# One hybrid layer step: SGU, HGRN and GLA branches plus MLP

A Trainium2 kernel in Tile, and a series of changes to it. Each change is traced through the code, then its result is given.

The kernel runs one layer for 256 prompt tokens and 8 sample tokens: a modulated input projection, three gated branches, an output projection and an MLP. `Stream` loads weight blocks through `raw` and `araw` tiles and splits each into `float32r` high and low parts (`whi`, `wlo`), and `granule` accumulates three products per pair in PSUM. After each granule in `linear`, `background()` advances `now[0]`, pumps the mixer generators held in `Queue`, and lets `slot()` issue queued level and sample products as well as steps of `Rounds`, which builds the modulation vectors. Blocks share the 28 slots of tag `b`, PSUM is divided into `mm`, `sm` and `ada` tiles, and the tracked tile accesses supply the semaphores between engines.

## The inputs

The reference program's inputs, by name, type and shape:

~~~text
x_prompt: float32 [1, 256, 2048]
x_sample: float32 [8, 1, 2048]
state_hgrn: float32 [1, 8, 8, 128, 128]
state_gla: float32 [1, 8, 4, 128, 256]
c_prompt: float32 [1, 2048]
c_sample: float32 [8, 2048]
w_ada: float32 [1, 2048, 12288]
b_ada: float32 [1, 12288]
g_pre_mix: float32 [1, 2048]
g_post_mix: float32 [1, 2048]
g_pre_mlp: float32 [1, 2048]
g_post_mlp: float32 [1, 2048]
w_in: float32 [1, 2048, 15376]
sgu_ln_g: float32 [1, 1024]
sgu_ln_b: float32 [1, 1024]
sgu_w_s: float32 [1, 8, 128, 128]
sgu_b_s: float32 [1, 8, 128]
hg_lb: float32 [1, 1024]
hg_norm_g: float32 [1, 128]
gla_w_up: float32 [1, 16, 512]
gla_b_up: float32 [1, 512]
gla_norm_g: float32 [1, 256]
w_branch: float32 [1, 3, 1024, 2048]
w_out: float32 [1, 2048, 2048]
w_mlp_up: float32 [1, 2048, 8192]
w_mlp_down: float32 [1, 8192, 2048]
~~~

## The kernel

This version passes the check below. Parts that the changes do not touch are left out, as marked.

~~~python
from contextlib import ExitStack
import concourse.bass as bass
import concourse.tile as tile
from concourse import mybir
from concourse._compat import with_exitstack
F32 = mybir.dt.float32
F32R = mybir.dt.float32r
I32 = mybir.dt.int32
AF = mybir.ActivationFunctionType
ALU = mybir.AluOpType
PSUM = bass.MemoryType.PSUM
DRAM = bass.MemoryType.DRAM
P = 128
D = 2048
KT = D // P
NP = 256
NS = 8
NT = NP + NS
NC = 1 + NS
BW = 1024
FF = 8192
EPS = 1e-6
GLA_TAU = 16.0
GLA_SCALE = 128.0 ** -0.5
LEVELS = (16, 8, 4, 2, 1)
KC = 4
CW = 256
RAW_BUFS = 4
ADA_RAW = 2
SPLIT_BUFS = 6
NBLK = 28
CHUNKS = (2, 2, 4, 4, 4)
LOAD_AT = (
# ... lines 34 to 39 left out
RATES = ((1.8, 0.5), (1.6, 0.5), (1.25, 0.5), (1.0, 0.5))
ST_BUFS = 4
VB_BUFS = 2
N_PRE = 6
PRE_AT = (2, 3, 4)
ADA_BATCH = (4, 8)
ADA_LEAD = 3
PAIRED = 72
LOAD_AHEAD = 5
SPLIT_AHEAD = 2
N_BRANCH = 3
READY = object()
SLOT_WAIT = 4
HELD_OWED = 1.0
LEVELS_HELD = 3
FETCHED = 3
AGE = 2
ADA_LAND = 4
@with_exitstack
def hybrid_step_kernel(
    ctx: ExitStack,
    tc: tile.TileContext,
    x_prompt, x_sample, state_hgrn, state_gla, c_prompt, c_sample, w_ada, b_ada,
    g_pre_mix, g_post_mix, g_pre_mlp, g_post_mlp, w_in, sgu_ln_g, sgu_ln_b, sgu_w_s,
    sgu_b_s, hg_lb, hg_norm_g, gla_w_up, gla_b_up, gla_norm_g, w_branch, w_out,
    w_mlp_up, w_mlp_down, consts, masks,
    y_prompt, y_sample, hgrn_prompt, gla_prompt, hgrn_sample, gla_sample, sgu_v_sample,
):
    nc = tc.nc
    V, S, T = nc.vector, nc.scalar, nc.tensor
    cp = ctx.enter_context(tc.tile_pool(name="cp", bufs=1))
    blkp = ctx.enter_context(tc.tile_pool(name="blkp", bufs=NBLK))
    rawp = ctx.enter_context(tc.tile_pool(name="rawp", bufs=RAW_BUFS))
    splp = ctx.enter_context(tc.tile_pool(name="splp", bufs=SPLIT_BUFS))
    tp = ctx.enter_context(tc.tile_pool(name="tp", bufs=2))
    dp = ctx.enter_context(tc.tile_pool(name="dp", bufs=1, space=DRAM))
    pmm = ctx.enter_context(tc.tile_pool(name="pmm", bufs=2, space=PSUM))
    psm = ctx.enter_context(tc.tile_pool(name="psm", bufs=3, space=PSUM))
    pada = ctx.enter_context(tc.tile_pool(name="pada", bufs=1, space=PSUM))
    uid = [0]
    def nm(s):
        uid[0] += 1
        return f"{s}_{uid[0]}"
    def blk(shape=None, dt=F32):
        shape = shape or [P, 4, NT]
        return blkp.tile(shape, dt, tag="b", name=nm("b"))
    def sm(shape=None):
        return psm.tile(shape or [P, 512], F32, tag="sm", name=nm("sm"))
    def tmp(shape, tag, bufs=2):
        return tp.tile(shape, F32, tag=tag, name=nm(tag), bufs=bufs)
    def const(shape, name, dt=F32):
        return cp.tile(shape, dt, tag=name, name=name)
    def mul(o, a, b):
        V.tensor_tensor(o, a, b, op=ALU.mult)
    def add(o, a, b):
        V.tensor_tensor(o, a, b, op=ALU.add)
    def sub(o, a, b):
        V.tensor_tensor(o, a, b, op=ALU.subtract)
    def split(src, hi, lo):
        S.copy(hi, src)
        sub(lo, src, hi.bitcast(F32))
    def apart(v):
        return v.rearrange("p n (r c) -> p n r c", r=2)
    def by_two(v):
        return v.rearrange("p n (c r) -> p n r c", r=2)
    def moving(v):
        return v.rearrange("p (r c) -> p c r", r=2)
    def split_tokens(src, hi, lo, t0=0, t1=NT):
        cs = slice(t0 // 2, t1 // 2)
        split(by_two(src), apart(hi)[:, :, :, cs], apart(lo)[:, :, :, cs])
# ... lines 110 to 116 left out
    def flat128(v):
        return v.rearrange("l (k p) -> (l k) p", p=P)
# ... lines 119 to 146 left out
    def small_vectors():
        ps = sm()
        T.transpose(ps[:, 0:128], st1, ident)
        T.transpose(ps[:, 128:128 + n2], st2[0:n2, :], ident[0:n2, 0:n2])
        V.tensor_copy(vec, ps[:, 0:128 + n2])
        V.tensor_scalar(vec[:, 172:175], vec[:, 172:175], 0.25, None, ALU.mult)
# ... lines 153 to 189 left out
    def rstd_sqrt(ms, scale, out):
        n, w = out.shape
        xx, aa = tmp([P, 16], "sx")[0:n, 0:w], tmp([P, 16], "sa")[0:n, 0:w]
        S.activation(out, ms, AF.Sqrt, scale=scale, bias=eps)
        V.tensor_scalar(xx, ms, scale, EPS, ALU.mult, ALU.add)
        V.reciprocal(out, out)
        mul(aa, out, out)
        V.scalar_tensor_tensor(aa, aa, -0.5, xx, ALU.mult, ALU.mult)
        V.scalar_tensor_tensor(out, aa, 1.5, out, ALU.add, ALU.mult)
    def fold(v, n):
        while n > 1:
            n //= 2
            add(v[:, 0:n, :], v[:, 0:n, :], v[:, n:2 * n, :])
    def sum_partitions(v, w):
        ps = sm([P, w])
        T.matmul(ps, ones, v[:, 0, :], start=True, stop=True)
        return ps
# ... lines 207 to 225 left out
    def transposed(x, k):
        ps = sm([P, 2, NP])
        hf, c0 = k // 8, (k % 8) * P
        for i in range(2):
            for t in range(2):
                T.transpose(ps[:, i, t * P:(t + 1) * P], x[t][hf][:, c0 + i * P:c0 + (i + 1) * P], ident)
        return ps
    def scale_rows(x, r):
        for hf in range(2):
            S.activation(x[0][hf], x[0][hf], AF.Copy, scale=r[:, 0:1])
            V.tensor_scalar(x[1][hf], x[1][hf], r[:, 1:2], None, ALU.mult)
# ... lines 237 to 244 left out
    def x_transposed(k, ps=None):
        if k % 4 == 0:
            xT.append(blk())
        ps = ps or transposed(xt, k)
        dst = xT[k // 4][:, k % 4:k % 4 + 2, 0:NP]
        if k % 4 == 0:
            S.copy(dst, ps)
        else:
            V.tensor_copy(dst, ps)
    mod = const([P, 6 * KT, NC], "mod")
    def ada_step(acc, k, w, n):
        for j in range(4):
            T.matmul(acc[32 * j:32 * j + 32, 0:n], cT[:, k, :], w[:, n * j:n * j + n], start=k == 0, stop=k == KT - 1)
    def ada_am(acc, n):
        am = tmp([P, 512], "gt")
        S.copy(am[:, 0:n], acc[:, 0:n])
        return am
    def ada_rows(am, n):
        ps = sm()
        for i in range(n // P):
            T.transpose(ps[:, i * P:(i + 1) * P], am[:, i * P:(i + 1) * P], ident)
        return ps.rearrange("p (i j c) -> p i j c", i=4, j=4)
    class Rounds:
        def __init__(self):
            self.todo, self.ws, self.done, self.at = [], [], None, 0
            self.pace, self.batch = 5, 1
        def load(self, place=None):
            r, k = self.todo.pop(0)
            ws = []
            for i in range(2):
                if place or self.ws:
                    w = blk([P, 1024])
                else:
                    w = rawp.tile([P, 1024], F32, tag="araw", name=nm("araw"), bufs=ADA_RAW)
                c0 = r * D + i * 1024
                nc.sync.dma_start(w, w_ada[0, k * P:(k + 1) * P, c0:c0 + 1024])
                ws.append(w)
            self.ws.append((r, k, ws))
            self.at = now[0]
        def full(self):
            if not self.ws:
                return False
            left = sum(1 for t in self.todo if t[0] == self.ws[0][0])
            return len(self.ws) >= self.batch or left == 0
        def due(self):
            if self.ws:
                return self.full() and now[0] >= self.at + ADA_LAND
            return self.done is not None and not self.todo and now[0] >= self.at + 2 * ADA_LAND
        def tick(self):
            if self.todo and not self.full() and now[0] >= self.at + self.pace:
                self.load()
        def steps(self, n=None):
            if self.done:
                r, am = self.done
                self.done = None
                rows = ada_rows(am, 512)
                ch = slice(r * KT, (r + 1) * KT)
                add(
                    mod[:, ch, :].rearrange("p (j i) c -> p i j c", i=4),
                    rows[:, :, :, 0:NC],
                    badaT[:, ch].rearrange("p (j i) -> p i j", i=4).unsqueeze(3).to_broadcast([P, 4, 4, NC]),
                )
            n = len(self.ws) if n is None else n
            for r, k, ws in self.ws[:n]:
                if k == 0:
                    self.acc = pada.tile([P, 512], F32, tag="ada", name=nm("ada"))
                for j in range(4):
                    T.matmul(self.acc[32 * j:32 * j + 32, :], cT[:, k, :], ws[j // 2][:, j % 2 * 512:j % 2 * 512 + 512], start=k == 0, stop=k == KT - 1)
                if k == KT - 1:
                    self.done = r, ada_am(self.acc, 512)
            del self.ws[:n]
        def drain(self):
            while self.todo or self.ws or self.done:
                if self.todo and not self.full():
                    self.load()
                else:
                    self.steps()
    rounds = Rounds()
    now = [0]
    class Queue:
        def __init__(self):
            self.g, self.owed, self.held = [], 0.0, None
        def step(self):
# ... lines 328 to 339 left out
        def pump(self, n=1.0):
            self.owed += n
            while self.g and self.owed > 0.0 and (self.held is None or self.held()):
                self.step()
            if not self.g:
                self.owed = 0.0
            if self.held is not None:
                self.owed = min(self.owed, HELD_OWED)
        def drain(self, gen=None):
            while self.g and (gen is None or gen in self.g):
                if self.held is not None and not self.held():
                    now[0] += 1
                    if not self.held():
                        slot()
                        continue
                self.step()
    bg, bs = Queue(), Queue()
    def run(gen):
        for _ in gen:
            pass
    def modulate(dst, src, xs, k0, n, A, B, hi, lo):
        d = dst[:, :, NP:NT]
        Q = nc.gpsimd
# ... lines 363 to 370 left out
    def modulate_first(src, xs, A, B, hi, lo, weights_lo):
        Q = nc.gpsimd
# ... lines 373 to 389 left out
    def load_due():
        while to_load and to_load[0][0] <= step[0]:
            _, part, b = to_load.pop(0)
            part.load(b)
    class First:
        def __init__(self, k0, n):
            self.k0, self.n, self.kn = k0, n, 4 // n
            self.nb = KT // self.kn
            self.w, self.at = {}, {}
        def load(self, b):
            queue = nc.gpsimd if self.k0 else nc.sync
            w = blk([P, self.kn, 2, self.n * P])
            w1 = w_ada[0, :, 0:2 * D].rearrange("k (r c) -> k r c", r=2)
            for i in range(self.kn):
                k = b * self.kn + i
                queue.dma_start(w[:, i], w1[k * P:(k + 1) * P, :, self.k0 * P:(self.k0 + self.n) * P])
            self.w[b] = w.rearrange("p k r c -> p k (r c)")
            self.at[b] = step[0]
        def steps(self, b):
            w = self.w.pop(b)
            if b == 0:
                self.acc = pada.tile([P, 512], F32, tag="ada", name=nm("ada"))
            for i in range(self.kn):
                ada_step(self.acc, b * self.kn + i, w[:, i], self.n * 64)
        def sums(self):
            self.am = ada_am(self.acc, self.n * 64)
# ... lines 416 to 452 left out
    FB = 1024
    NFB = FF // FB
    def blocks(w, k0, nk, c0, width=CW):
        kc = min(nk, 1024 // width)
        return [(w, k0 + kb, kc, c0, width) for kb in range(0, nk, kc)]
    def plan():
# ... lines 459 to 468 left out
        for n in range(N_BRANCH):
            if n:
                g0 = 5120 if n == 1 else 8192
                for s in range(4):
                    out += blocks(win, 0, KT, g0 + s * CW)
            for m in range(8):
                out += blocks(win, 0, KT, 9232 + n * D + m * CW) + blocks(w_branch[0, n], 0, 8, m * CW)
        for m in range(8):
            out += blocks(w_out[0], 0, KT, m * CW)
        gap_at.append(len(out))
        for f in range(NFB + 1):
            if f < NFB:
                if f == 0:
                    out += blocks(w_mlp_up[0], 0, KT, 0, 2 * CW)
                for m in range(0 if f else 2, FB // CW):
                    out += blocks(w_mlp_up[0], 0, KT, f * FB + m * CW)
            if f:
                for m in range(8):
                    out += blocks(w_mlp_down[0], (f - 1) * (FB // P), FB // P, m * CW)
        return out
    class Stream:
        def __init__(self, items):
            self.items, self.raw, self.parts, self.at = items, {}, {}, 0
            self.half_at = None
        def load(self, i):
            w, k, n, c0, width = self.items[i]
            if i < PAIRED and n == 4:
                assert self.items[i + 1][1:4] == (k, n, c0 + width)
                self.raw[i], self.raw[i + 1] = [], []
                spare = i % 6 == 4 and i < PAIRED - 20
                for h in range(2):
                    if spare:
                        t = rawp.tile([P, 2, 2 * width], F32, tag="araw", name=nm("araw"), bufs=ADA_RAW)
                    else:
                        t = rawp.tile([P, 2, 2 * width], F32, tag="raw", name=nm("raw"))
                    r0 = (k + 2 * h) * P
                    nc.sync.dma_start(t, w[r0:r0 + 2 * P, c0:c0 + 2 * width].rearrange("(k p) c -> p k c", p=P))
                    self.raw[i].append(t[:, :, 0:width])
                    self.raw[i + 1].append(t[:, :, width:2 * width])
                return
            if n == 2 and i % 3 == 2:
                t = rawp.tile([P, n, width], F32, tag="araw", name=nm("araw"), bufs=ADA_RAW)
            else:
                t = rawp.tile([P, n, width], F32, tag="raw", name=nm("raw"))
            for h in range(2) if i == 0 else [None]:
                a, b = (0, n) if h is None else (h * n // 2, (h + 1) * n // 2)
                nc.sync.dma_start(t[:, a:b, :], w[(k + a) * P:(k + b) * P, c0:c0 + width].rearrange("(k p) c -> p k c", p=P))
            self.raw[i] = [t[:, 0:n // 2, :], t[:, n // 2:n, :]]
        def half_hi(self, i):
            n, width = self.items[i][2], self.items[i][4]
            hi = splp.tile([P, n // 2, width], F32R, tag="whi", name=nm("whi"))
            lo = splp.tile([P, n // 2, width], F32R, tag="wlo", name=nm("wlo"))
            raw = self.raw[i].pop(0)
            self.last = [S.copy(hi, raw).ins, None]
            self.parts.setdefault(i, []).append((hi, lo))
            def low():
                self.last[1] = V.tensor_tensor(lo, raw, hi.bitcast(F32), op=ALU.subtract).ins
            return low
        def split_half(self, i):
            self.half_hi(i)()
        def split(self, i):
            while self.raw[i]:
                self.split_half(i)
            del self.raw[i]
        def ahead(self):
            if self.at == self.half_at:
                self.split_half(self.at + SPLIT_AHEAD)
                return
            end = len(self.items)
            for i in range(self.at, min(self.at + SPLIT_AHEAD + 1, end)):
                if i not in self.parts or i in self.raw:
                    if i not in self.raw:
                        self.load(i)
                    self.split(i)
            last = self.at + LOAD_AHEAD
            if self.items[min(last + 2, end - 1)][2] == 2:
                last += 2
            for i in range(self.at + SPLIT_AHEAD + 1, min(last + 1, end)):
                if i not in self.raw:
                    self.load(i)
        def next(self):
            self.ahead()
            self.at += 1
            return self.items[self.at - 1], self.parts.pop(self.at - 1)
    stream = []
    def granule(w, k0, n, c0, width, accs, xh, xl, k, first, last, done=None, between=None):
# ... lines 555 to 557 left out
        for acc0, m0 in [(acc, 2 * i) for i, acc in enumerate(accs)]:
            for j in range(n):
                for m in range(m0, min(m0 + 2, width // P)):
                    o = acc0[:, m % 2, 0:NT]
                    a, b = (p[:, j % h, m * P:(m + 1) * P] for p in parts[j // h])
                    T.matmul(o, a, xh(k + j), start=first and j == 0, stop=False)
                    T.matmul(o, a, xl(k + j), start=False, stop=False)
                    T.matmul(o, b, xh(k + j), start=False, stop=last and j == n - 1)
            if done:
                done(acc0)
# ... lines 568 to 570 left out
    def first_granule(accs, done, between):
        item, parts = stream[0].next()
        for j in range(2):
            a, b = (p[:, 0, :] for p in parts[j])
            for i, (w, x) in enumerate(((a, hH(j)), (b, hH(j)), (a, hL(j)))):
                for m in range(4):
                    T.matmul(accs[m // 2][:, m % 2, 0:NT], w[:, m * P:(m + 1) * P], x, start=j == 0 and i == 0, stop=j == 1 and i == 2)
        for acc in accs:
            done(acc)
        between()
        stream[0].ahead()
    levels, samples = [], []
    def slot():
        lv = [x for x in levels if x[0] + AGE <= now[0]][:2]
        sv = [x for x in samples if x[0] + AGE <= now[0]]
        del levels[:len(lv)]
        del samples[:len(sv)]
        if lv:
            pl = sm([P, 2, 8, 32])
            for i, (_, lhs, rhs, _) in enumerate(lv):
                for h in range(4):
                    for hf in range(2):
                        for b in range(4):
                            t0 = hf * P + b * 32
                            T.matmul(pl[32 * b:32 * b + 32, i, 2 * h + hf, :], lhs[:, h, t0:t0 + 32], rhs[:, h, t0:t0 + 32], start=True, stop=True)
        if sv:
            G, qm, os_ = sv[0][1]
            nh = 512 // G.dv
            po = sm([P, G.dv])
            for h in range(4):
                for i, (_, _, b, sts) in enumerate(sv):
                    T.matmul(po[32 * h:32 * h + 32, :], qm[:, h, b, :], sts[h // nh][:, h % nh, :], start=i == 0, stop=i == len(sv) - 1)
        if rounds.due():
            rounds.steps()
        for i, (_, _, _, put) in enumerate(lv):
            put(pl[:, i])
        if sv:
            if sv[0][2] == 0:
                V.tensor_copy(os_, po)
            else:
                add(os_, os_, po)
    later = []
    def background():
        now[0] += 1
        while later and later[0][0] < now[0]:
            later.pop(0)[1]()
        bg.pump(rate[0])
        bs.pump(rate[1])
        wait = max([now[0] + 1 - AGE - x[0] for x in levels + samples] + [0])
        if wait and any(x[1][0].i == 2 for x in samples):
            wait += 2
        if rounds.due() and (wait or now[0] >= rounds.at + rounds.pace) or wait >= SLOT_WAIT:
            slot()
        rounds.tick()
    def new_acc():
        return pmm.tile([P, 2, 512], F32, tag="mm", name=nm("mm"))
    def linear(w, k0, nk, c0, width, xh, xl):
        acc = new_acc()
        kc = min(nk, 1024 // width)
        for kb in range(0, nk, kc):
            granule(w, k0, kc, c0, width, [acc], xh, xl, kb, kb == 0, kb + kc == nk)
            background()
        return acc[:, 0:width // P, 0:NT]
    def tiles(bl):
        return lambda k: moving(bl[k // 4][:, k % 4, :])
    def pair(b, g):
        return b[:, 2 * g:2 * g + 2, :]
    def hH(k):
        return moving(hh[k // 4][:, k % 4, :])
    def hL(k):
        return moving(hl[k // 4][:, k % 4, :])
    win = w_in[0]
    def zin(c0, width=CW):
        return linear(win, 0, KT, c0, width, hH, hL)
    uT, vF = [blk(), blk()], [blk(), blk()]
    HQ, HF, HI = ([blk(), blk()] for _ in range(3))
# ... lines 647 to 657 left out
    def const_a(src):
        consts_a.append(blk([P, 8, P]))
        nc.sync.dma_start(consts_a[-1], src)
# ... lines 661 to 687 left out
    def busy(acc, w):
        T.matmul(acc[:, 0, 0:w], ident, xt[0][0][:, 0:w], start=True, stop=True)
# ... lines 690 to 697 left out
    def weights_lo(j):
        half_lo() if j == 0 else stream[0].split_half(0)
# ... lines 700 to 709 left out
    for ci, n in enumerate(CHUNKS):
# ... lines 711 to 715 left out
        for gi in range(ng):
            if ci or gi:
                accs = [new_acc() for _ in range(gn)]
            todo = begin[gi * gn:gi * gn + gn]
            def evict(acc):
                c0, dst, fn = todo.pop(0)
                z = acc[:, :, 0:NT]
                if ci:
                    add(dst, dst, z)
                elif todo:
                    S.copy(dst, z)
                else:
                    V.tensor_copy(dst, z)
                if final and fn is not None:
                    S.activation(dst, dst, fn)
            def between():
                step[0] += 1
                if not final:
                    next(nxt, None)
            load_due()
            if ci or gi:
                granule(win, 0, n, begin[gi * gn][0], gn * CW, accs, hH, hL, k0, True, True, evict, between)
            else:
                first_granule(accs, evict, between)
            if ci == 0 and 2 * gi + 8 < KT:
                x_transposed(2 * gi + 8)
            if final:
                if gi == 4:
                    nc.sync.dma_start(cst[:, 256:904], consts[:, 256:904])
                    nc.sync.dma_start(msk, masks.rearrange("p (l t) -> p l t", l=6))
                if gi % 4 == 0:
                    rounds.steps()
                    rounds.load()
                if gi % 3 == 0 and srcs_a:
                    const_a(srcs_a.pop(0))
        if not final:
            run(nxt)
        k0 += n
    order.__exit__(None, None, None)
    def to_tokens(vt):
        ps = sm()
        for m in range(2):
            for t in range(2):
                T.transpose(ps[:, (2 * m + t) * P:(2 * m + t + 1) * P], vt[:, m, t * P:(t + 1) * P], ident)
        return ps.rearrange("p (m t f) -> p t m f", m=2, t=2)
    def rows_of(blks, prompt):
        for g in range(2 * len(blks)):
            pt = to_tokens(pair(blks[g // 2], g % 2))
            yield 0.1
            S.copy(prompt(0, g).rearrange("p (m f) -> p m f", m=2), pt[:, 0])
            V.tensor_copy(prompt(1, g).rearrange("p (m f) -> p m f", m=2), pt[:, 1])
            yield 0.5
    def sample_rows(blks):
        n = len(blks)
        rows = srow.rearrange("p k b -> p (k b)")[:, 0:4 * n * NS].rearrange("p (b k) -> p k b", k=4 * n)
        for i, b in enumerate(blks):
            V.tensor_copy(rows[:, 4 * i:4 * i + 4, :], b[:, :, NP:NT])
        yield READY
        ps = sm([P, P])
        T.transpose(ps, srow.rearrange("p k b -> p (k b)"), ident)
        vs = tmp([32 * n, P], "sqs", 1)
        S.copy(vs, ps[0:32 * n])
# ... lines 778 to 871 left out
    def log_sigmoid(out, z, a):
        S.activation(a, z, AF.Abs)
        yield
        S.activation(a, a, AF.Exp, scale=-1.0)
        yield 1.6
        S.activation(a, a, AF.Ln, bias=1.0)
        yield 1.8
        V.scalar_tensor_tensor(out, z, 0.0, a, ALU.min, ALU.subtract)
        yield
    att = const([P, 8, P], "att")
    nc.gpsimd.memset(att, 0.0)
    vs_d = dp.tile([3, 8 * NS, P], F32, tag="vs_d", name="vs_d")
    class Group:
        pass
    def hg_group(i):
        G = Group()
# ... lines 888 to 917 left out
    def gla_group():
        G = Group()
        G.dv, G.i = 256, 2
        G.q, G.g, G.k, G.v = blk(), blk(), blk(), [blk(), blk()]
        wl = blk([P, 512 + NT])
        wup, lr = wl[:, 0:512], wl[:, 512:512 + NT]
        nc.gpsimd.memset(wl, 0.0)
        nc.gpsimd.dma_start(wup[0:16], gla_w_up[0])
        for s in range(2):
            z = zin(6144 + s * CW)
            S.copy(pair(G.q, s), z)
        for s in range(2):
            z = zin(6656 + s * CW)
            S.activation(pair(G.k, s), z, AF.Copy, scale=GLA_SCALE)
        z = zin(9216, P)
        S.copy(lr[0:16], z[0:16, 0, :])
        for s in range(4):
            z = zin(7168 + s * CW)
            S.copy(pair(G.v[s // 2], s % 2), z)
            ps = sm()
            T.matmul(ps[:, 0:NT], wup[:, s * P:(s + 1) * P], lr, start=True, stop=True)
            V.tensor_scalar(G.g[:, s, :], ps[:, 0:NT], bupT[:, s:s + 1], None, ALU.add)
        G.s_in = lambda b, h, n: state_gla[0, b, h:h + n].rearrange("h k v -> k h v")
        G.s_out = lambda b, h, n: gla_sample[0, b, h:h + n].rearrange("h k v -> k h v")
        G.p_out = lambda h, n: gla_prompt[0, 0, h:h + n].rearrange("h k v -> k h v")
        def gates():
            yield from log_sigmoid(G.g, G.g, blk())
            V.tensor_scalar(G.g, G.g, 1.0 / GLA_TAU, None, ALU.mult)
            yield
        G.gates = gates
        return G
    def samples_r(G):
# ... lines 950 to 959 left out
        def fetch(b, h):
            st = tmp([P, nh, dv], "st", ST_BUFS)
            nc.gpsimd.dma_start(st, G.s_in(b, h, nh))
            ahead.append((st, now[0]))
        def values(b, h):
            v = tmp([P, 4, P], "vbc", VB_BUFS)
            r0 = 4 * nj * b + h * nj
            nc.gpsimd.dma_start(v, vs_d[G.i, r0:r0 + 4, :].partition_broadcast(P))
            vals.append((v.rearrange("p (h j) v -> p h (j v)", h=nh), now[0]))
# ... lines 969 to 1002 left out
    def mixer_r(G):
        dv = G.dv
        nj, nh = dv // P, 512 // dv
        W = 4 * dv
        def v4(b, w):
            return b[:, :, 0:NP].rearrange("p h (n j) -> p h n j", j=w)
# ... lines 1009 to 1013 left out
        def vr(t, h):
            return vb[h // nh][:, t, (h % nh) * dv:(h % nh + 1) * dv]
# ... lines 1016 to 1024 left out
        def level(li, lhs, rhs):
            def put(ps):
                V.copy_predicated(a32, msk[:, li:li + 1, :].to_broadcast([P, 8, 32]), ps)
            levels.append((now[0], lhs, rhs, put))
# ... lines 1029 to 1121 left out
        ot = [blk([P, 2, 512]) for _ in range(nj)]
        def at(hf, h):
            return ot[h // nh][:, hf, (h % nh) * dv:(h % nh + 1) * dv]
        for hf in range(2):
# ... lines 1126 to 1148 left out
        for j in range(nj):
            for h2 in range(2):
                ps = sm([P, 2, NP])
                for i in range(2):
                    for hf in range(2):
                        T.transpose(ps[:, i, hf * P:(hf + 1) * P], at(hf, 2 * h2 + i)[:, j * P:(j + 1) * P], ident)
                yield 0.2
                S.copy(pair(o[j], h2)[:, :, 0:NP], ps)
                yield 0.6
        G.o = o
    def finish(i):
        bg.drain(gens[i])
        G = Gs[i]
        while not hasattr(G, "os"):
            bs.drain(bs.g[0])
        for j in range(G.dv // P):
            ps = sm([P, P])
            T.transpose(ps, G.os[:, j * P:(j + 1) * P], ident)
            V.tensor_copy(G.o[j][:, :, NP:NT], ps.rearrange("p (h c) -> p h c", h=4)[:, :, 0:NS])
    gens, Gs = [], []
    for i in range(2):
        Gs.append(hg_group(i))
        gens.append(mixer_r(Gs[i]))
        bg.g.append(gens[i])
    rate[:] = RATES[0]
    Gs.append(gla_group())
    gens.append(mixer_r(Gs[2]))
    bg.g.append(gens[2])
    mg = [None] * 4
    mh, ml = [], []
    def yparts(ys):
        h, l = [], []
        for y in ys:
            a, b = blk(dt=F32R), blk(dt=F32R)
            split_tokens(y, a, b)
# ... lines 1184 to 1187 left out
    def branch(n, parts):
        for m in range(8):
            if m == 0:
                yh, yl = parts()
            z = zin(9232 + n * D + m * CW)
            gt = tmp([P, 2, NT], "gt")
            S.activation(gt, z, AF.Tanh, scale=0.5)
            pr = linear(w_branch[0, n], 0, 8, m * CW, CW, yh, yl)
            if n == 0 and m % 2 == 0:
                mg[m // 2] = blk()
            dst = pair(mg[m // 2], m % 2)
            if n == 0:
                V.scalar_tensor_tensor(dst, gt, 1.0, pr, ALU.add, ALU.mult)
            else:
                V.scalar_tensor_tensor(gt, gt, 1.0, pr, ALU.add, ALU.mult)
                add(dst, dst, gt)
            if n == 2 and m % 2 == 1:
                a, b = blk(dt=F32R), blk(dt=F32R)
                split_tokens(mg[m // 2], a, b)
                mh.append(a)
                ml.append(b)
    def gate_tiles(c0):
        out = [blk(), blk()]
        for s in range(4):
            z = zin(c0 + s * CW)
            gt = pair(out[s // 2], s % 2)
            S.activation(gt, z, AF.Tanh, scale=0.5)
            V.scalar_tensor_tensor(gt, gt, 1.0, z, ALU.add, ALU.mult)
        return out
    def parts_a():
        bg.drain(gen_a)
        return yparts(uT)
    def parts_b(gates):
        for i in range(2):
            finish(i)
            o = Gs[i].o[0]
            V.scalar_tensor_tensor(o, o, hgnT, gates[i], ALU.mult, ALU.mult)
        return yparts([Gs[0].o[0], Gs[1].o[0]])
    def parts_c(gates):
        finish(2)
        h, l = [], []
        for j, o in enumerate(Gs[2].o):
            for hd in range(4):
                g = gates[hd // 2][:, 2 * (hd % 2) + j, :]
                V.scalar_tensor_tensor(o[:, hd, :], o[:, hd, :], glanT[:, j:j + 1], g, ALU.mult, ALU.mult)
            a, b = blk(dt=F32R), blk(dt=F32R)
            split_tokens(o, a, b)
            h.append(a)
            l.append(b)
            bg.owed -= 0.8
        return (lambda k: moving(h[k % 2][:, k // 2, :])), (lambda k: moving(l[k % 2][:, k // 2, :]))
    rate[:] = RATES[1]
    branch(0, parts_a)
    gates_b = gate_tiles(5120)
    rounds.batch = 2
    branch(1, lambda: parts_b(gates_b))
    rate[:] = RATES[2]
    rounds.pace, rounds.batch = 4, 4
    gates_c = gate_tiles(8192)
    rate[:] = RATES[3]
    branch(2, lambda: parts_c(gates_c))
    order.__exit__(None, None, None)
    G1 = const([P, KT, NC], "G1")
    mul(G1, mod[:, 2 * KT:3 * KT, :], gpostT.unsqueeze(2).to_broadcast([P, KT, NC]))
    x1 = [[blk([P, 1024]) for _ in range(2)] for _ in range(2)]
    for t in range(2):
        for hf in range(2):
            nc.gpsimd.dma_start(x1[t][hf], x_prompt[0, t * P:(t + 1) * P, hf * 1024:(hf + 1) * 1024])
    sqacc = tmp([P, NT], "a32", 1)
    gs = tmp([P, KT, NS], "gs", 1)
    def gated(m, src, Gv):
# ... lines 1259 to 1261 left out
        if m < 7:
            S.activation(sq, src, AF.Square)
        else:
            S.activation(sq[:, 0, :], src[:, 0, :], AF.Square)
        V.tensor_scalar(g[:, 1, 0:NP], src[:, 1, 0:NP], Gv[:, k + 1, 0:1], None, ALU.mult)
# ... lines 1267 to 1276 left out
    def in_rows(rows, t, m):
        c0 = (m % 4) * CW
        return rows[t][m // 4][:, c0:c0 + CW].rearrange("p (m f) -> p m f", m=2)
    def products(m, t, g, pt):
        V.scalar_tensor_tensor(g[:, 1, 0:CW].rearrange("p (m f) -> p m f", m=2), in_rows(x1, t, m), 1.0, pt[:, t], ALU.mult, ALU.mult,
                               accum_out=sums[:, 0, t, m:m + 1])
    def squares(m, t, g, pt):
        S.activation(g[:, 0, 0:CW].rearrange("p (m f) -> p m f", m=2), pt[:, t], AF.Square, accum_out=sums[:, 1, t, m:m + 1])
    def put_rows(m, pt, rows):
        S.copy(in_rows(rows, 0, m), pt[:, 0])
        V.tensor_copy(in_rows(rows, 1, m), pt[:, 1])
    def block_rows(m, g):
        pt = to_tokens(g)
        for t in range(2):
            products(m, t, g, pt)
        put_rows(m, pt, og)
        for t in range(2):
            squares(m, t, g, pt)
# ... lines 1295 to 1329 left out
    Q = nc.gpsimd
    rounds.steps(2)
    g = gated(7, z, G1)
    sp = tmp([P, 2, KT, NS], "os2", 1)
    Q.tensor_tensor(sp[:, 0], gs, xsT, op=ALU.mult)
    Q.tensor_tensor(sp[:, 1], gs, gs, op=ALU.mult)
    def rest_of_split():
        stream[0].half_at = None
        stream[0].ahead()
    r1 = norms(rest_of_split)
    rs = tmp([P, 2, 2 + NS], "rr", 1)
    Q.tensor_tensor(rs[:, 0], r1, r1, op=ALU.add)
    Q.tensor_tensor(rs[:, 1], r1, r1, op=ALU.mult)
    pt = new_acc()
    for t in range(2):
        for i in range(2):
            T.transpose(pt[:, t, i * P:(i + 1) * P], g[:, i, t * P:(t + 1) * P], ident)
    pt = pt[:, :, 0:CW].rearrange("p t (m f) -> p t m f", m=2)
    rounds.steps(1)
    ps = sm([P, 2, KT, NS])
    T.matmul(ps.rearrange("p s k b -> p (s k b)"), ones, sp.rearrange("p s k b -> p (s k b)"), start=True, stop=True)
    for t in range(2):
        squares(7, t, g, pt)
    for t in (0, 1):
        products(7, t, g, pt)
    both = xx3[:, 0:2]
    V.reduce_sum(both[:, :, 2:2 + NS], ps.rearrange("p s k b -> p s b k"), axis=mybir.AxisListType.X)
    V.reduce_sum(both[:, :, 0:2], sums, axis=mybir.AxisListType.X)
    rounds.steps(3)
    d1 = tmp([P, 2, P], "vt")
    for t in range(2):
        S.activation(d1[:, t, :], ident, AF.Copy, scale=r1[:, t:t + 1])
    for t in range(2):
        S.copy(in_rows(og, t, 7), pt[:, t])
    xa = tmp([P, KT, NS], "xsn", 1)
    Q.tensor_tensor(gs, gs, r1[:, 2:2 + NS].unsqueeze(1).to_broadcast([P, KT, NS]), op=ALU.mult)
    Q.tensor_tensor(xsT, xsT, gs, op=ALU.add)
    Q.tensor_tensor(xa, xsT, A2[:, :, 1:NC], op=ALU.mult)
    mul(both, both, rs)
    q = tmp([P, 2 + NS], "fs")
    V.reduce_sum(q, xx3.rearrange("p s c -> p c s"), axis=mybir.AxisListType.X)
    V.tensor_scalar(q, q, 0.0, None, ALU.max)
    r2 = tmp([P, 2 + NS], "rr0", 1)
    rstd_sqrt(q, 1.0 / D, r2)
    dg = tmp([P, 4, P], "gt")
    for t in range(2):
        V.tensor_scalar(dg[:, t, :], ident, r2[:, t:t + 1], None, ALU.mult)
        S.activation(dg[:, 2 + t, :], d1[:, t, :], AF.Copy, scale=r2[:, t:t + 1])
    Q.tensor_tensor(xa, xa, r2[:, 2:2 + NS].unsqueeze(1).to_broadcast([P, KT, NS]), op=ALU.mult)
    Q.tensor_tensor(xa, xa, B2[:, :, 1:NC], op=ALU.add)
    h2h, h2l = [blk(dt=F32R) for _ in range(4)], [blk(dt=F32R) for _ in range(4)]
    def residual(q):
        cs = slice(q % 2 * 512, q % 2 * 512 + 512)
        for t in range(2):
            x = x1[t][q // 2][:, cs]
            V.scalar_tensor_tensor(x, og[t][q // 2][:, cs], r1[:, t:t + 1], x, ALU.mult, ALU.add)
    def quad(q):
        hs, ls = (apart(h[q])[:, :, :, NP // 2:NT // 2] for h in (h2h, h2l))
# ... lines 1388 to 1390 left out
        for i2 in range(2):
            if q > 0:
                ps = sm([P, 2, NP])
            vt = tmp([P, 2, NT], "vt")
            for i in range(2):
# ... lines 1396 to 1488 left out
    by_pe = [(0, 1, 0), (1, 1, 0), (1, 0, 0)]
    def piece(rows, t, hf, c0):
        return rows[t][hf][:, c0:c0 + 512]
    ah, al = last
# ... lines 1493 to 1496 left out
    def last_tile(i):
        o = new_acc()[:, 0, 0:NT]
        for k in range(8):
            j, parts = k % 4, weights[k // 4]
            a, b = (p[:, j % 2, i * P:(i + 1) * P] for p in parts[j // 2])
            T.matmul(o, a, ah(k), start=k == 0, stop=False)
            T.matmul(o, a, al(k), start=False, stop=False)
            T.matmul(o, b, ah(k), start=False, stop=k == 7)
        d = dst[:, i, :]
        add(d, d, o)
        S.activation(sq[:, i, :], d, AF.Square)
        V.tensor_scalar(g[:, i, 0:NP], d[:, 0:NP], G2[:, 14 + i, 0:1], None, ALU.mult)
    def row_sums(ps, v, first):
        for t in range(2):
            T.matmul(ps[:, t:t + 1], v[:, t * P:(t + 1) * P], ones[:, 0:1], start=first and t == 0, stop=False, skip_group_check=True)
        T.matmul(ps[:, 2:2 + NS], ones, v[:, NP:NT], start=False, stop=not first, skip_group_check=True)
    def last_transposes(i):
        for t in range(2):
            T.transpose(pt[:, t, i * P:(i + 1) * P], g[:, i, t * P:(t + 1) * P], ident)
    last_tile(0)
    add(sqacc, sqacc, sq[:, 0, :])
    last_tile(1)
    pt, ps = sm([P, 2, CW]), sm([P, 2 + NS])
    last_transposes(0)
    row_sums(ps, sqacc, True)
    row_sums(ps, sq[:, 1, :], False)
    r3 = tmp([P, 2 + NS], "nr", 1)
    rstd_sqrt(ps, 1.0 / D, r3)
    last_transposes(1)
    sums_pe = {}
    for i, p in enumerate(by_pe):
        if i < 2:
            sums_pe[p] = new_acc()[:, 0, :]
            T.matmul(sums_pe[p], ident, piece(x1, *p), start=True, stop=False, skip_group_check=True)
        else:
            sums_pe[p] = pada.tile([P, 512], F32, tag="ada", name=nm("ada"))
    c7 = slice(3 * CW, 4 * CW)
    for t in range(2):
        S.copy(yt[t][1][:, c7], pt[:, t])
    dg = tmp([P, 2, P], "vt")
    for t in range(2):
        S.activation(dg[:, t, :], ident, AF.Copy, scale=r3[:, t:t + 1])
    def put(eng, t, hf, c0):
        eng.dma_start(y_prompt[0, t * P:(t + 1) * P, hf * 1024 + c0:hf * 1024 + c0 + 512], piece(yt, t, hf, c0))
    def by_vector(t, hf, c0):
        y = piece(yt, t, hf, c0)
        V.scalar_tensor_tensor(y, y, r3[:, t:t + 1], piece(x1, t, hf, c0), ALU.mult, ALU.add)
        put(nc.sync, t, hf, c0)
    def by_products(p):
        T.matmul(sums_pe[p], dg[:, p[0], :], piece(yt, *p), start=False, stop=True, skip_group_check=True)
        S.copy(piece(yt, *p), sums_pe[p])
    Q.tensor_tensor(gs[:, 14:16, :], dst[:, :, NP:NT], G2[:, 14:16, 1:NC], op=ALU.mult)
    ys = tmp([P, NS, KT], "sqs", 1)
    Q.tensor_tensor(gs, gs, r3[:, 2:2 + NS].unsqueeze(1).to_broadcast([P, KT, NS]), op=ALU.mult)
    Q.tensor_tensor(ys.rearrange("p b k -> p k b"), gs, xsT, op=ALU.add)
    by_products(by_pe[0])
    by_products(by_pe[1])
    ps = sm([P, P])
    T.transpose(ps, ys.rearrange("p b k -> p (b k)"), ident)
    p2 = by_pe[2]
    T.matmul(sums_pe[p2], ident, piece(x1, *p2), start=True, stop=False, skip_group_check=True)
    by_vector(0, 0, 0)
    by_vector(0, 0, 512)
    put(nc.sync, *by_pe[0])
    by_vector(0, 1, 512)
    put(nc.sync, *by_pe[1])
    yo = tmp([P, P], "xsn", 1)
    V.tensor_copy(yo, ps)
    nc.scalar.dma_start(y_sample.rearrange("b o (k p) -> (b o k) p", p=P), yo)
    by_products(p2)
    put(nc.scalar, *p2)
    by_vector(1, 0, 512)
    by_vector(1, 1, 512)
    order.__exit__(None, None, None)
_INS = ['x_prompt', 'x_sample', 'state_hgrn', 'state_gla', 'c_prompt', 'c_sample', 'w_ada', 'b_ada', 'g_pre_mix', 'g_post_mix', 'g_pre_mlp', 'g_post_mlp', 'w_in', 'sgu_ln_g', 'sgu_ln_b', 'sgu_w_s', 'sgu_b_s', 'hg_lb', 'hg_norm_g', 'gla_w_up', 'gla_b_up', 'gla_norm_g', 'w_branch', 'w_out', 'w_mlp_up', 'w_mlp_down']
_OUTS = [(1, 256, 2048), (8, 1, 2048), (1, 1, 8, 128, 128), (1, 1, 4, 128, 256), (1, 8, 8, 128, 128), (1, 8, 4, 128, 256), (1, 8, 1, 1024)]
def _constants():
    import numpy as np
    c = np.zeros((P, 904), np.float32)
    c[:, 0:128] = np.eye(P)
    c[:, 128:256] = 1.0
    c[:, 256:384] = np.triu(np.ones((P, P)))
# ... lines 1579 to 1587 left out
def kernel(**inputs):
    import numpy as _np
    import concourse.bacc as _bacc
    import concourse.tile as _tile
    from concourse import mybir as _mybir
    from concourse.bass_utils import run_bass_kernel_spmd as _run
    nc = _bacc.Bacc("TRN2", target_bir_lowering=False, num_devices=1)
    arrays, args = {}, []
    c, m = _constants()
    given = [(n, inputs[n]) for n in _INS] + [("consts", c), ("masks", m)]
    for name, a in given:
        a = _np.ascontiguousarray(a)
        arrays[f"in_{name}_dram"] = a
        args.append(nc.dram_tensor(f"in_{name}_dram", a.shape, _mybir.dt.from_np(a.dtype), kind="ExternalInput").ap())
    for i, shape in enumerate(_OUTS):
        args.append(nc.dram_tensor(f"out_{i}_dram", shape, _mybir.dt.float32, kind="ExternalOutput").ap())
# ... lines 1604 to 1608 left out
~~~

## The check

Each version is built for the chip and then run in the instruction-level simulator with its race detector on. The run must end, and the outputs must be finite and agree with the reference within bounds. A version can fail by a data race (a PSUM bank conflict among them), a semaphore race, a deadlock, NaN or inf, wrong values, a read of memory that it has not written, or a refusal by the build. The simulator fills memory that was never written with NaN and refuses most reads of bytes that still belong to an earlier tile. Tile gives a tile its slot at its first write; tiles of one tag take their slots in the order in which the code first writes them, while other ready work may be reordered; a deadlock over slots is found when the kernel is built.

## Change 1, to the kernel above

This one passes the check and is taken as given; a later change starts from it.

~~~diff
--- before.py
+++ after.py
@@ -55,6 +55,11 @@
 FETCHED = 3
 AGE = 2
 ADA_LAND = 4
+FETCH = 256
+FETCH_AT = 105
+FETCH_MAX = 176
+LEVEL_N = 128
+QUIET = 6
 @with_exitstack
 def hybrid_step_kernel(
     ctx: ExitStack,
@@ -66,7 +71,23 @@
     y_prompt, y_sample, hgrn_prompt, gla_prompt, hgrn_sample, gla_sample, sgu_v_sample,
 ):
     nc = tc.nc
-    V, S, T = nc.vector, nc.scalar, nc.tensor
+    V, S = nc.vector, nc.scalar
+    class Products:
+        def __init__(self):
+            self.n, self.short = 0, {}
+        def matmul(self, out, w, x, **kw):
+            self.n += 4 if w.dtype == F32 else 2
+            return nc.tensor.matmul(out, w, x, **kw)
+        def transpose(self, *a):
+            self.n += 2
+            return nc.tensor.transpose(*a)
+        def spread(self, n):
+            c, at = divmod(self.n - FETCH_AT, FETCH)
+            a = min(n, FETCH - at)
+            return {c: self.short.get(c, 0) + a, c + 1: n - a}
+        def room(self, n):
+            return max(self.spread(n).values()) <= FETCH_MAX
+    T = Products()
     cp = ctx.enter_context(tc.tile_pool(name="cp", bufs=1))
     blkp = ctx.enter_context(tc.tile_pool(name="blkp", bufs=NBLK))
     rawp = ctx.enter_context(tc.tile_pool(name="rawp", bufs=RAW_BUFS))
@@ -267,7 +288,7 @@
     class Rounds:
         def __init__(self):
             self.todo, self.ws, self.done, self.at = [], [], None, 0
-            self.pace, self.batch = 5, 1
+            self.pace, self.batch, self.gap = 5, 1, 0
         def load(self, place=None):
             r, k = self.todo.pop(0)
             ws = []
@@ -291,7 +312,7 @@
                 return self.full() and now[0] >= self.at + ADA_LAND
             return self.done is not None and not self.todo and now[0] >= self.at + 2 * ADA_LAND
         def tick(self):
-            if self.todo and not self.full() and now[0] >= self.at + self.pace:
+            if self.todo and not self.full() and now[0] >= self.at + (self.gap or self.pace):
                 self.load()
         def steps(self, n=None):
             if self.done:
@@ -583,6 +604,11 @@
     def slot():
         lv = [x for x in levels if x[0] + AGE <= now[0]][:2]
         sv = [x for x in samples if x[0] + AGE <= now[0]]
+        late = max([now[0] - x[0] for x in lv] + [0]) >= AGE + SLOT_WAIT + 3
+        while lv and not T.room(LEVEL_N * len(lv) + 16 * len(sv)) and (len(lv) == 2 or not late):
+            lv.pop()
+        if lv or sv:
+            T.short = T.spread(LEVEL_N * len(lv) + 16 * len(sv))
         del levels[:len(lv)]
         del samples[:len(sv)]
         if lv:
@@ -609,8 +635,12 @@
                 V.tensor_copy(os_, po)
             else:
                 add(os_, os_, po)
-    later = []
+    later, narrow = [], [-QUIET, True]
     def background():
+        if levels or samples:
+            narrow[0] = now[0]
+        if rounds.gap:
+            rounds.batch = 1 if narrow[1] and now[0] < narrow[0] + QUIET else 2
         now[0] += 1
         while later and later[0][0] < now[0]:
             later.pop(0)[1]()
@@ -619,7 +649,7 @@
         wait = max([now[0] + 1 - AGE - x[0] for x in levels + samples] + [0])
         if wait and any(x[1][0].i == 2 for x in samples):
             wait += 2
-        if rounds.due() and (wait or now[0] >= rounds.at + rounds.pace) or wait >= SLOT_WAIT:
+        if rounds.due() and (wait or now[0] >= rounds.at + rounds.pace * (rounds.batch if rounds.gap else 1)) or wait >= SLOT_WAIT:
             slot()
         rounds.tick()
     def new_acc():
@@ -743,8 +773,9 @@
                 if gi == 4:
                     nc.sync.dma_start(cst[:, 256:904], consts[:, 256:904])
                     nc.sync.dma_start(msk, masks.rearrange("p (l t) -> p l t", l=6))
-                if gi % 4 == 0:
+                if gi in (6, 12, 18):
                     rounds.steps()
+                if gi in (0, 2, 6, 8, 12, 14, 18):
                     rounds.load()
                 if gi % 3 == 0 and srcs_a:
                     const_a(srcs_a.pop(0))
@@ -1171,6 +1202,7 @@
         gens.append(mixer_r(Gs[i]))
         bg.g.append(gens[i])
     rate[:] = RATES[0]
+    rounds.gap = 2
     Gs.append(gla_group())
     gens.append(mixer_r(Gs[2]))
     bg.g.append(gens[2])
@@ -1239,10 +1271,10 @@
     rate[:] = RATES[1]
     branch(0, parts_a)
     gates_b = gate_tiles(5120)
-    rounds.batch = 2
+    narrow[1] = False
     branch(1, lambda: parts_b(gates_b))
     rate[:] = RATES[2]
-    rounds.pace, rounds.batch = 4, 4
+    rounds.pace, rounds.batch, rounds.gap = 4, 4, 0
     gates_c = gate_tiles(8192)
     rate[:] = RATES[3]
     branch(2, lambda: parts_c(gates_c))
~~~

## Change 2, on top of change 1

This one passes the check and is taken as given; a later change starts from it.

~~~diff
--- before.py
+++ after.py
@@ -1397,9 +1397,11 @@
     Q.tensor_tensor(gs, gs, r1[:, 2:2 + NS].unsqueeze(1).to_broadcast([P, KT, NS]), op=ALU.mult)
     Q.tensor_tensor(xsT, xsT, gs, op=ALU.add)
     Q.tensor_tensor(xa, xsT, A2[:, :, 1:NC], op=ALU.mult)
-    mul(both, both, rs)
-    q = tmp([P, 2 + NS], "fs")
-    V.reduce_sum(q, xx3.rearrange("p s c -> p c s"), axis=mybir.AxisListType.X)
+    q = tmp([P, 2 + NS], "rr", 1)
+    mul(q, both[:, 1], r1)
+    V.scalar_tensor_tensor(q, both[:, 0], 2.0, q, ALU.mult, ALU.add)
+    mul(q, q, r1)
+    add(q, q, xx0)
     V.tensor_scalar(q, q, 0.0, None, ALU.max)
     r2 = tmp([P, 2 + NS], "rr0", 1)
     rstd_sqrt(q, 1.0 / D, r2)
@@ -1557,17 +1559,14 @@
     last_transposes(1)
     sums_pe = {}
     for i, p in enumerate(by_pe):
-        if i < 2:
-            sums_pe[p] = new_acc()[:, 0, :]
-            T.matmul(sums_pe[p], ident, piece(x1, *p), start=True, stop=False, skip_group_check=True)
-        else:
-            sums_pe[p] = pada.tile([P, 512], F32, tag="ada", name=nm("ada"))
+        sums_pe[p] = new_acc()[:, 0, :] if i < 2 else sm()
+        T.matmul(sums_pe[p], ident, piece(x1, *p), start=True, stop=False, skip_group_check=True)
     c7 = slice(3 * CW, 4 * CW)
-    for t in range(2):
-        S.copy(yt[t][1][:, c7], pt[:, t])
     dg = tmp([P, 2, P], "vt")
     for t in range(2):
         S.activation(dg[:, t, :], ident, AF.Copy, scale=r3[:, t:t + 1])
+    for t in range(2):
+        S.copy(yt[t][1][:, c7], pt[:, t])
     def put(eng, t, hf, c0):
         eng.dma_start(y_prompt[0, t * P:(t + 1) * P, hf * 1024 + c0:hf * 1024 + c0 + 512], piece(yt, t, hf, c0))
     def by_vector(t, hf, c0):
@@ -1577,28 +1576,22 @@
     def by_products(p):
         T.matmul(sums_pe[p], dg[:, p[0], :], piece(yt, *p), start=False, stop=True, skip_group_check=True)
         S.copy(piece(yt, *p), sums_pe[p])
+        put(nc.scalar, *p)
     Q.tensor_tensor(gs[:, 14:16, :], dst[:, :, NP:NT], G2[:, 14:16, 1:NC], op=ALU.mult)
     ys = tmp([P, NS, KT], "sqs", 1)
     Q.tensor_tensor(gs, gs, r3[:, 2:2 + NS].unsqueeze(1).to_broadcast([P, KT, NS]), op=ALU.mult)
     Q.tensor_tensor(ys.rearrange("p b k -> p k b"), gs, xsT, op=ALU.add)
+    by_vector(0, 0, 0)
     by_products(by_pe[0])
-    by_products(by_pe[1])
     ps = sm([P, P])
     T.transpose(ps, ys.rearrange("p b k -> p (b k)"), ident)
-    p2 = by_pe[2]
-    T.matmul(sums_pe[p2], ident, piece(x1, *p2), start=True, stop=False, skip_group_check=True)
-    by_vector(0, 0, 0)
-    by_vector(0, 0, 512)
-    put(nc.sync, *by_pe[0])
-    by_vector(0, 1, 512)
-    put(nc.sync, *by_pe[1])
     yo = tmp([P, P], "xsn", 1)
-    V.tensor_copy(yo, ps)
+    S.copy(yo, ps)
     nc.scalar.dma_start(y_sample.rearrange("b o (k p) -> (b o k) p", p=P), yo)
-    by_products(p2)
-    put(nc.scalar, *p2)
-    by_vector(1, 0, 512)
-    by_vector(1, 1, 512)
+    by_products(by_pe[1])
+    by_products(by_pe[2])
+    for p in ((0, 0, 512), (0, 1, 512), (1, 0, 512), (1, 1, 512)):
+        by_vector(*p)
     order.__exit__(None, None, None)
 _INS = ['x_prompt', 'x_sample', 'state_hgrn', 'state_gla', 'c_prompt', 'c_sample', 'w_ada', 'b_ada', 'g_pre_mix', 'g_post_mix', 'g_pre_mlp', 'g_post_mlp', 'w_in', 'sgu_ln_g', 'sgu_ln_b', 'sgu_w_s', 'sgu_b_s', 'hg_lb', 'hg_norm_g', 'gla_w_up', 'gla_b_up', 'gla_norm_g', 'w_branch', 'w_out', 'w_mlp_up', 'w_mlp_down']
 _OUTS = [(1, 256, 2048), (8, 1, 2048), (1, 1, 8, 128, 128), (1, 1, 4, 128, 256), (1, 8, 8, 128, 128), (1, 8, 4, 128, 256), (1, 8, 1, 1024)]
~~~

## Change 3, to the kernel above

~~~diff
--- before.py
+++ after.py
@@ -1525,17 +1525,14 @@
     last_transposes(1)
     sums_pe = {}
     for i, p in enumerate(by_pe):
-        if i < 2:
-            sums_pe[p] = new_acc()[:, 0, :]
-            T.matmul(sums_pe[p], ident, piece(x1, *p), start=True, stop=False, skip_group_check=True)
-        else:
-            sums_pe[p] = pada.tile([P, 512], F32, tag="ada", name=nm("ada"))
+        sums_pe[p] = new_acc()[:, 0, :] if i < 2 else sm()
+        T.matmul(sums_pe[p], ident, piece(x1, *p), start=True, stop=False, skip_group_check=True)
     c7 = slice(3 * CW, 4 * CW)
-    for t in range(2):
-        S.copy(yt[t][1][:, c7], pt[:, t])
     dg = tmp([P, 2, P], "vt")
     for t in range(2):
         S.activation(dg[:, t, :], ident, AF.Copy, scale=r3[:, t:t + 1])
+    for t in range(2):
+        S.copy(yt[t][1][:, c7], pt[:, t])
     def put(eng, t, hf, c0):
         eng.dma_start(y_prompt[0, t * P:(t + 1) * P, hf * 1024 + c0:hf * 1024 + c0 + 512], piece(yt, t, hf, c0))
     def by_vector(t, hf, c0):
~~~

The change takes the third `sums_pe` tile from `sm()` with its `ident` product issued in the loop, and writes `dg` before the copies into `yt`. Two things are to be checked: whether the later `ps = sm([P, P])` gets a slot while `sums_pe[p2]` is live, and whether the remaining `start=True` product on `sums_pe[p2]` leaves `piece(x1, *p2)` counted exactly once.

`pt` and the first `ps` hold two of the three `sm` slots, and the loop's `sm()` for `(1, 0, 0)` takes the third. The first `ps` is last read inside `rstd_sqrt(ps, 1.0 / D, r3)`, ahead of the loop. `pt` is last read by `S.copy(yt[t][1][:, c7], pt[:, t])`, which moves behind `dg` but still stands ahead of `ps = sm([P, P])`. When the transpose of `ys` first writes the new `ps`, both older tiles have every reader earlier in the code, so a slot comes free while `sums_pe[p2]` keeps its own.

Three products write `sums_pe[p2]`: the loop's `ident` product, the remaining `ident` product, both with `start=True`, and the `dg` product with `start=False`. The tile is 512 fp32, one 2 KiB bank. The Trainium skill's PSUM page says that a first product clears the bank's written-bits and overwrites its outputs, so the second `ident` product replaces the first. The `dg` product then adds onto set bits. `piece(x1, *p2)` enters exactly once.

Verdict: it passes the check.

Result: the version passed the check.

## Change 4, on top of change 2

~~~diff
--- before.py
+++ after.py
@@ -1397,11 +1397,9 @@
     Q.tensor_tensor(gs, gs, r1[:, 2:2 + NS].unsqueeze(1).to_broadcast([P, KT, NS]), op=ALU.mult)
     Q.tensor_tensor(xsT, xsT, gs, op=ALU.add)
     Q.tensor_tensor(xa, xsT, A2[:, :, 1:NC], op=ALU.mult)
-    q = tmp([P, 2 + NS], "rr", 1)
-    mul(q, both[:, 1], r1)
-    V.scalar_tensor_tensor(q, both[:, 0], 2.0, q, ALU.mult, ALU.add)
-    mul(q, q, r1)
-    add(q, q, xx0)
+    mul(both, both, rs)
+    q = tmp([P, 2 + NS], "fs")
+    V.reduce_sum(q, xx3.rearrange("p s c -> p c s"), axis=mybir.AxisListType.X)
     V.tensor_scalar(q, q, 0.0, None, ALU.max)
     r2 = tmp([P, 2 + NS], "rr0", 1)
     rstd_sqrt(q, 1.0 / D, r2)
~~~

The change computes `q` by multiplying `both` by `rs` in place and summing the planes of `xx3` into an `fs` tile, replacing the stepwise form with `r1` and `xx0`. Two things are to be checked: whether `rs` still holds twice `r1` and its square when `both` is multiplied, and whether all three planes of `xx3` are written with the right summands before `reduce_sum`.

`rs` is a `[P, 2, 2 + NS]` tile of tag `rr`, one slot. GpSimd writes plane 0 with `r1 + r1` and plane 1 with `r1 * r1`. Down to `mul(both, both, rs)` the printed lines only read `r1`, and `q` now belongs to `fs`, so nothing else is first written in the `rr` slot. The multiply depends on both GpSimd writes through `rs`. It therefore meets twice `r1` and its square, plane against plane, ten columns each.

`both` is the view `xx3[:, 0:2]`. One `reduce_sum` fills columns 2 to 9 of both planes and the other columns 0 and 1, so all twenty sums exist before the in-place multiply. The third plane is filled in lines left out; the kernel printed above sums the same planes with the same line, and none of the diffs up to here edits a writer of that plane. `V.reduce_sum(q, xx3.rearrange("p s c -> p c s"), ...)` comes after the multiply and reads its output, so it is held behind it. `q` becomes `2 * r1 * both[:, 0]` plus `r1` squared times `both[:, 1]` plus plane 2.

Verdict: it passes the check.

Result: the version passed the check.

## Change 5, on top of change 3

~~~diff
--- before.py
+++ after.py
@@ -1352,7 +1352,7 @@
         squares(7, t, g, pt)
     for t in (0, 1):
         products(7, t, g, pt)
-    both = xx3[:, 0:2]
+    both = tmp([P, 2, 2 + NS], "fs")
     V.reduce_sum(both[:, :, 2:2 + NS], ps.rearrange("p s k b -> p s b k"), axis=mybir.AxisListType.X)
     V.reduce_sum(both[:, :, 0:2], sums, axis=mybir.AxisListType.X)
     rounds.steps(3)
@@ -1365,9 +1365,11 @@
     Q.tensor_tensor(gs, gs, r1[:, 2:2 + NS].unsqueeze(1).to_broadcast([P, KT, NS]), op=ALU.mult)
     Q.tensor_tensor(xsT, xsT, gs, op=ALU.add)
     Q.tensor_tensor(xa, xsT, A2[:, :, 1:NC], op=ALU.mult)
-    mul(both, both, rs)
-    q = tmp([P, 2 + NS], "fs")
-    V.reduce_sum(q, xx3.rearrange("p s c -> p c s"), axis=mybir.AxisListType.X)
+    q = tmp([P, 2 + NS], "rr", 1)
+    mul(q, both[:, 1], r1)
+    V.scalar_tensor_tensor(q, both[:, 0], 2.0, q, ALU.mult, ALU.add)
+    mul(q, q, r1)
+    add(q, q, xx0)
     V.tensor_scalar(q, q, 0.0, None, ALU.max)
     r2 = tmp([P, 2 + NS], "rr0", 1)
     rstd_sqrt(q, 1.0 / D, r2)
@@ -1531,8 +1533,6 @@
     dg = tmp([P, 2, P], "vt")
     for t in range(2):
         S.activation(dg[:, t, :], ident, AF.Copy, scale=r3[:, t:t + 1])
-    for t in range(2):
-        S.copy(yt[t][1][:, c7], pt[:, t])
     def put(eng, t, hf, c0):
         eng.dma_start(y_prompt[0, t * P:(t + 1) * P, hf * 1024 + c0:hf * 1024 + c0 + 512], piece(yt, t, hf, c0))
     def by_vector(t, hf, c0):
~~~

The change moves `both` into its own `fs` tile, computes `q` stepwise from `both`, `r1` and `xx0` in the `rr` tag, and deletes the two copies from `pt` into `yt`. Two things are to be checked: whether `xx0` and `both` supply every term of `q`, and whether columns `c7` of `yt[t][1]` hold their values when `by_vector` reads them.

`both` is now its own `fs` tile, and the two `reduce_sum` lines write columns 2 to 9 and 0 to 1 of its two planes, all twenty values. The four lines on `q` form `2 * r1 * both[:, 0]` plus `r1` squared times `both[:, 1]` plus `xx0`, in the slot of `rs`, which has lost its reader. This part does not touch `yt`; the decision falls at the second place.

`last_transposes` puts the final 256 output features into `pt`, and the deleted copies were what carried `pt` into columns 768 to 1023 of `yt[t][1]`. `by_products` on `by_pe[0]` and `by_pe[1]` reads columns 0 to 511, and the first two `by_vector` calls read `yt[0][0]`. Then `by_vector(0, 1, 512)` reads columns 512 to 1023 of `yt[0][1]` in `V.scalar_tensor_tensor(y, y, ...)`. The upper half of that range was never written for this tile, so its slot holds there what was left from before, and the read is refused. On a chip, stale bytes would reach columns 1792 to 2047 of `y_prompt`.

Verdict: it reads memory that it has not written, or goes out of bounds.

Result: the version read memory that it had not written, or went out of bounds.

~~~text
RuntimeError: Attempt to read data for sbuf tensor b_3899_23763 (id: 3508) accessed memory that's potentially conflicting with
  - b_3417_20781 (line 85, id: 3059)
~~~
